# Row sums of a float32 tensor over its last axis

A Trainium2 kernel in Tile, and a series of changes to it. Each change is traced through the code, then its result is given.

The kernel sums 16384 rows of 1024 float32 values, laid out as 128 rows on each of 128 partitions. An 8-row load named "first" goes out from `nc.sync`; seven 16-row loads and four shorter `run_` loads go out from `nc.gpsimd` into three rotating buffers and `ends`, each load with its own semaphore. VectorE sums the first seven blocks with `vec` and counts them in `summed`, which a load into a reused buffer waits on; the last 16-row block and the last eight rows are shared between VectorE's `halves` and ScalarE's `act`. Two of those last rows arrive split: the left part is summed early and its sum is placed in `ends` beside the right part, and one more `halves` adds them. Most sums are stored early from `nc.scalar`, and the last 16 per partition from `nc.sync` after `done` and `acts`.

## The reference

~~~python
import numpy as np
def setup_inputs():
    batch, seq, dim = 32, 512, 1024
    return {
        "x": np.random.randn(batch, seq, dim).astype(np.float32),
    }
def reference(x: np.ndarray) -> np.ndarray:
    return np.sum(x, axis=-1).astype(np.float32)
import numpy as _np_drawn
_drawn = setup_inputs
def setup_inputs():
    _np_drawn.random.seed(184264718)
    return _drawn()
~~~

## The kernel

This version passes the check below.

~~~python
from contextlib import ExitStack
import concourse.bass as bass
import concourse.tile as tile
from concourse import mybir
from concourse._compat import with_exitstack
def issue_first_load_at_entry(nc):
    main, *rest = nc.main_func.blocks
    SP = mybir.EngineType.SP
    for block in rest:
        insts = list(block.instructions)
        at = next(
            (k for k, i in enumerate(insts) if isinstance(i, mybir.InstDMACopy) and i.engine == SP),
            None,
        )
        if at is None:
            continue
        load = insts.pop(at)
        assert not load.sync_info.on_wait
        block.instructions = insts
        entry = list(main.instructions)
        k = next(k for k, i in enumerate(entry) if isinstance(i, mybir.InstDrain) and i.engine == SP)
        main.instructions = entry[:k] + [load] + entry[k:]
        return
@with_exitstack
def kernel_body(
    ctx: ExitStack,
    tc: tile.TileContext,
    x: bass.AP,
    out: bass.AP,
):
    nc = tc.nc
    nc.at_finalize(issue_first_load_at_entry)
    tc.close()
    tc.compile()
    fp32 = mybir.dt.float32
    P = 128
    batch, seq, dim = x.shape
    rows = batch * seq
    J = rows // P
    BIG = 16
    x_r = x.flatten_outer_dims()
    out_r = out.rearrange("b s -> (b s)")
    ONE = BIG
    TWO = J - ONE
    def region(first, n):
        lo, hi = first * P, (first + n) * P
        return (
            x_r[lo:hi, :].rearrange("(p j) d -> p j d", j=n),
            out_r[lo:hi].rearrange("(p j) -> p j", j=n),
        )
    x_a, out_a = region(0, ONE)
    x_b, out_b = region(ONE, TWO)
    def rows_from(j, n):
        if j < ONE:
            return x_a[:, j : j + n, :]
        return x_b[:, j - ONE : j - ONE + n, :]
    last = J // BIG - 1
    tail = last * BIG
    FIRST = 8
    bufs = [
        ctx.enter_context(nc.sbuf_tensor(f"rows_{k}", [P, BIG * dim], fp32))
        for k in range(3)
    ]
    sums = ctx.enter_context(nc.sbuf_tensor("sums", [P, J], fp32))
    SIXTH, EIGHTH = 484, 774
    ends = ctx.enter_context(
        nc.sbuf_tensor("ends", [P, 2 * dim - SIXTH - EIGHTH + 4], fp32)
    )
    unread = [
        ctx.enter_context(nc.psum_tensor(f"unread_{k}", [P, dim], fp32)) for k in range(4)
    ]
    def semaphore(name):
        return ctx.enter_context(nc.semaphore(name=name))
    def block_of(t, a, n):
        return t[:, a * dim : (a + n) * dim].rearrange("p (n d) -> p n d", d=dim)
    def load(dst, src, k):
        sem = semaphore(f"load_{k}")
        if k == "first":
            nc.sync.dma_start(out=dst, in_=src).then_inc(sem, 16)
        else:
            nc.gpsimd.dma_start(out=dst, in_=src, single_packet=True).then_inc(sem, 16)
        return sem
    summed = semaphore("summed")
    def vec(j, block):
        n = block.shape[1]
        return nc.vector.tensor_reduce(
            out=sums[:, j : j + n],
            in_=block,
            axis=mybir.AxisListType.X,
            op=mybir.AluOpType.add,
        )
    def halves(dst, src):
        n = src.shape[-1] // 2
        return nc.vector.tensor_tensor_reduce(
            out=src[:, :n],
            in0=src[:, :n],
            in1=src[:, n:],
            scale=1.0,
            scalar=0.0,
            op0=mybir.AluOpType.add,
            op1=mybir.AluOpType.add,
            accum_out=dst,
        )
    acts = semaphore("acts")
    n_acts = 0
    def act(j, src, landed=None):
        nonlocal n_acts
        if landed is not None:
            nc.scalar.wait_ge(landed, 16)
        if n_acts >= len(unread):
            nc.scalar.wait_ge(acts, n_acts - len(unread) + 1)
        nc.scalar.activation(
            out=unread[n_acts % len(unread)][:, :],
            in_=src,
            func=mybir.ActivationFunctionType.Copy,
            accum_out=sums[:, j : j + 1],
        ).then_inc(acts, 1)
        n_acts += 1
    t = bufs[0]
    block = block_of(t, 0, FIRST)
    landed = load(block, rows_from(tail, FIRST), "first")
    loads = [(landed, tail, block)]
    for g in range(last):
        t = bufs[(1 + g) % 3]
        if g > 1:
            nc.gpsimd.wait_ge(summed, g - 1)
        block = block_of(t, 0, BIG)
        loads.append((load(block, rows_from(g * BIG, BIG), g), g * BIG, block))
    j = tail + FIRST
    t = bufs[(1 + last) % 3]
    rows5, left6 = block_of(t, 0, 5), t[:, 5 * dim : 5 * dim + SIXTH]
    c = 6 * dim
    row7, left8 = t[:, c : c + dim], t[:, c + dim : c + dim + EIGHTH]
    six = dim - SIXTH + 2
    whole6, whole8 = ends[:, :six], ends[:, six:]
    right6, right8 = whole6[:, 1:-1], whole8[:, 1:-1]
    nc.vector.memset(ends[:, six - 1 :: whole8.shape[-1]], 0.0)
    for landed, first, block in loads[:-1]:
        nc.vector.wait_ge(landed, 16)
        vec(first, block).then_inc(summed, 1)
    nc.gpsimd.wait_ge(summed, last - 1)
    line = rows_from(j, 8).rearrange("p n d -> p (n d)")
    runs = ((t[:, : 5 * dim + SIXTH], 0), (t[:, c : c + dim + EIGHTH], 6 * dim),
            (right6, 5 * dim + SIXTH), (right8, 7 * dim + EIGHTH))
    five, seventh, sixth, eighth = (
        load(dst, line[:, at : at + dst.shape[-1]], f"run_{k}")
        for k, (dst, at) in enumerate(runs)
    )
    def sum_of(row):
        return sums[:, j + row : j + row + 1]
    paired = semaphore("paired")
    carried = semaphore("carried")
    landed, first, block = loads[-1]
    n_pairs = 10
    nc.vector.wait_ge(landed, 16)
    for q in range(n_pairs):
        op = halves(sums[:, first + q : first + q + 1], block[:, q, :])
    op.then_inc(paired, 1)
    for q in range(n_pairs, BIG):
        act(first + q, block[:, q, :], landed if q == n_pairs else None)
    n_early = n_acts
    nc.vector.wait_ge(five, 16)
    halves(whole6[:, :1], left6).then_inc(carried, 1)
    for q in range(3):
        halves(sum_of(q), rows5[:, q, :])
    for q in range(3, 5):
        act(j + q, rows5[:, q, :], five if q == 3 else None)
    act(j + 6, row7, seventh)
    early = semaphore("early")
    nc.scalar.wait_ge(acts, n_early)
    nc.scalar.wait_ge(paired, 1)
    nc.scalar.wait_ge(seventh, 16)
    nc.scalar.dma_start(out=out_b[:, : TWO - BIG], in_=sums[:, ONE : J - BIG]).then_inc(early, 16)
    nc.scalar.dma_start(out=out_a, in_=sums[:, :ONE]).then_inc(early, 16)
    nc.scalar.wait_ge(early, 32)
    done = semaphore("done")
    nc.vector.wait_ge(seventh, 16)
    halves(whole8[:, :1], left8).then_inc(carried, 1)
    nc.vector.wait_ge(sixth, 16)
    nc.vector.wait_ge(carried, 1)
    halves(sum_of(5), whole6)
    nc.vector.wait_ge(eighth, 16)
    nc.vector.wait_ge(carried, 2)
    halves(sum_of(7), whole8).then_inc(done, 1)
    stored = semaphore("stored")
    nc.sync.wait_ge(done, 1)
    nc.sync.wait_ge(acts, n_acts)
    nc.sync.dma_start(out=out_b[:, TWO - BIG :], in_=sums[:, J - BIG :]).then_inc(stored, 16)
    nc.sync.wait_ge(stored, 16)
_INS = ['x']
_OUTS = [((32, 512), 'float32')]
def kernel(**inputs):
    import numpy as _np
    import concourse.bacc as _bacc
    import concourse.tile as _tile
    from concourse import mybir as _mybir
    from concourse.bass_utils import run_bass_kernel_spmd as _run
    nc = _bacc.Bacc("TRN2", target_bir_lowering=False, num_devices=1)
    arrays, args = {}, []
    for name in _INS:
        a = _np.ascontiguousarray(inputs[name])
        if a.dtype.kind in "iu":
            a = a.astype(_np.int64)
        arrays[f"in_{name}_dram"] = a
        args.append(nc.dram_tensor(f"in_{name}_dram", a.shape, _mybir.dt.from_np(a.dtype), kind="ExternalInput").ap())
    for i, (shape, dtype) in enumerate(_OUTS):
        dt = _mybir.dt.from_np(_np.dtype(dtype))
        args.append(nc.dram_tensor(f"out_{i}_dram", shape, dt, kind="ExternalOutput").ap())
    with _tile.TileContext(nc) as tc:
        kernel_body(tc, *args)
    r = _run(nc, [arrays], core_ids=[0])
    got = tuple(r.results[0][f"out_{i}_dram"] for i in range(len(_OUTS)))
    return got[0]
~~~

## The check

Each version is built for the chip and then run in the instruction-level simulator with its race detector on. The run must end, and the outputs must be finite and agree with the reference within bounds. A version can fail by a data race (a PSUM bank conflict among them), a semaphore race, a deadlock, NaN or inf, wrong values, a read of memory that it has not written, or a refusal by the build. The simulator fills memory that was never written with NaN and refuses most reads of bytes that still belong to an earlier tile. Tile gives a tile its slot at its first write; tiles of one tag take their slots in the order in which the code first writes them, while other ready work may be reordered; a deadlock over slots is found when the kernel is built.

## Change 1, to the kernel above

~~~diff
--- before.py
+++ after.py
@@ -57,15 +57,18 @@
     last = J // BIG - 1
     tail = last * BIG
     FIRST = 8
+    taken = (nc.sbuf_base + 31) // 32 * 32
+    ctx.enter_context(nc.sbuf_tensor("unused", [P, -taken % 4096], mybir.dt.uint8))
     bufs = [
         ctx.enter_context(nc.sbuf_tensor(f"rows_{k}", [P, BIG * dim], fp32))
         for k in range(3)
     ]
+    SIXTH, EIGHTH = 512, 768
+    PAD = 64
+    ends = ctx.enter_context(
+        nc.sbuf_tensor("ends", [P, 2 * (dim + PAD) - SIXTH - EIGHTH], fp32)
+    )
     sums = ctx.enter_context(nc.sbuf_tensor("sums", [P, J], fp32))
-    SIXTH, EIGHTH = 484, 774
-    ends = ctx.enter_context(
-        nc.sbuf_tensor("ends", [P, 2 * dim - SIXTH - EIGHTH + 4], fp32)
-    )
     unread = [
         ctx.enter_context(nc.psum_tensor(f"unread_{k}", [P, dim], fp32)) for k in range(4)
     ]
@@ -131,14 +134,16 @@
     rows5, left6 = block_of(t, 0, 5), t[:, 5 * dim : 5 * dim + SIXTH]
     c = 6 * dim
     row7, left8 = t[:, c : c + dim], t[:, c + dim : c + dim + EIGHTH]
-    six = dim - SIXTH + 2
-    whole6, whole8 = ends[:, :six], ends[:, six:]
-    right6, right8 = whole6[:, 1:-1], whole8[:, 1:-1]
-    nc.vector.memset(ends[:, six - 1 :: whole8.shape[-1]], 0.0)
+    n6, n8 = dim - SIXTH, dim - EIGHTH
+    right6, right8 = ends[:, :n6], ends[:, n6 + PAD : n6 + PAD + n8]
+    whole6, whole8 = ends[:, : n6 + 2], ends[:, n6 + PAD : n6 + PAD + n8 + 2]
+    left_sums = [w[:, -2:-1] for w in (whole6, whole8)]
+    for w in (whole6, whole8):
+        nc.vector.memset(w[:, -1:], 0.0)
     for landed, first, block in loads[:-1]:
         nc.vector.wait_ge(landed, 16)
         vec(first, block).then_inc(summed, 1)
-    nc.gpsimd.wait_ge(summed, last - 1)
+    nc.sync.wait_ge(summed, last - 1)
     line = rows_from(j, 8).rearrange("p n d -> p (n d)")
     runs = ((t[:, : 5 * dim + SIXTH], 0), (t[:, c : c + dim + EIGHTH], 6 * dim),
             (right6, 5 * dim + SIXTH), (right8, 7 * dim + EIGHTH))
@@ -160,7 +165,7 @@
         act(first + q, block[:, q, :], landed if q == n_pairs else None)
     n_early = n_acts
     nc.vector.wait_ge(five, 16)
-    halves(whole6[:, :1], left6).then_inc(carried, 1)
+    halves(left_sums[0], left6).then_inc(carried, 1)
     for q in range(3):
         halves(sum_of(q), rows5[:, q, :])
     for q in range(3, 5):
@@ -175,7 +180,7 @@
     nc.scalar.wait_ge(early, 32)
     done = semaphore("done")
     nc.vector.wait_ge(seventh, 16)
-    halves(whole8[:, :1], left8).then_inc(carried, 1)
+    halves(left_sums[1], left8).then_inc(carried, 1)
     nc.vector.wait_ge(sixth, 16)
     nc.vector.wait_ge(carried, 1)
     halves(sum_of(5), whole6)
~~~

The change pads and re-lays out `ends`, puts each left sum after its right part, and moves the `summed` wait before the `run_` loads from `nc.gpsimd` to `nc.sync`. Two things are to be checked: whether `whole6` and `whole8` hold exactly the right part, the left sum and a zero, and whether the `run_` loads into `t` start only after its earlier rows are summed.

`n6` is 512 and `n8` is 256, so `whole6` is columns 0 to 513 of `ends` and `whole8` columns 576 to 833, inside its 896. The `sixth` load fills 0 to 511, `left_sums[0]` is 512 and the memset takes 513; `whole8` splits alike at 832 and 833. The layout holds.

`load` sends all but `"first"` out on `nc.gpsimd`, the four `run_` loads included. The first two of these write `t`, which is `bufs[2]`, last filled by the load of g = 4. The last wait before them on that queue is `nc.gpsimd.wait_ge(summed, g - 1)` at g = 6, which asks for 5: the sums of `"first"` and g = 0 to 3. `nc.sync.wait_ge(summed, last - 1)` asks for 6 but holds only the SP queue.

So `run_0` can write columns 0 to 5631 of `rows_2` while the g = 4 load is still writing them, before `vec` reads them. The Trainium skill's page "DMA: Bandwidth & Descriptors" says that sharing a queue does not order two DMAs' writes. The two writes race.

Verdict: it fails with a data race.

Result: the version failed with a data race.

~~~text
RaceCondition: Single-core race (core 0)
WRITE(rows_2) without proper synchronization with prior op WRITE(rows_2) that updates load_4 to 16, but this WRITE only waited on load_4 >= 0. Both are SDMA packets (numbered per (queue, engine) ring, over the whole run, in the order their producers registered them): prior is packets on SWDGE queue 0 (qPoolDynamic) engines 0,1,2,3,4,5,6,7,8,9,10,11,12,13,14,15 (#4 on engine 0); current is packets on SWDGE queue 0 (qPoolDynamic) engines 0,1,2,3,4,5,6,7,8,9,10,11,12,13,14,15 (#7 on engine 0): same ring (engine 0), but no packet from #4 up to (not including) #7 carries DMB or WB, and a bit on the [cut]
[cut]
~~~

## Change 2, to the kernel above

~~~diff
--- before.py
+++ after.py
@@ -57,15 +57,18 @@
     last = J // BIG - 1
     tail = last * BIG
     FIRST = 8
+    taken = (nc.sbuf_base + 31) // 32 * 32
+    ctx.enter_context(nc.sbuf_tensor("unused", [P, -taken % 4096], mybir.dt.uint8))
     bufs = [
         ctx.enter_context(nc.sbuf_tensor(f"rows_{k}", [P, BIG * dim], fp32))
         for k in range(3)
     ]
+    SIXTH, EIGHTH = 512, 768
+    PAD = 64
+    ends = ctx.enter_context(
+        nc.sbuf_tensor("ends", [P, 2 * (dim + PAD) - SIXTH - EIGHTH], fp32)
+    )
     sums = ctx.enter_context(nc.sbuf_tensor("sums", [P, J], fp32))
-    SIXTH, EIGHTH = 484, 774
-    ends = ctx.enter_context(
-        nc.sbuf_tensor("ends", [P, 2 * dim - SIXTH - EIGHTH + 4], fp32)
-    )
     unread = [
         ctx.enter_context(nc.psum_tensor(f"unread_{k}", [P, dim], fp32)) for k in range(4)
     ]
@@ -75,10 +78,7 @@
         return t[:, a * dim : (a + n) * dim].rearrange("p (n d) -> p n d", d=dim)
     def load(dst, src, k):
         sem = semaphore(f"load_{k}")
-        if k == "first":
-            nc.sync.dma_start(out=dst, in_=src).then_inc(sem, 16)
-        else:
-            nc.gpsimd.dma_start(out=dst, in_=src, single_packet=True).then_inc(sem, 16)
+        nc.sync.dma_start(out=dst, in_=src).then_inc(sem, 16)
         return sem
     summed = semaphore("summed")
     def vec(j, block):
@@ -123,7 +123,7 @@
     for g in range(last):
         t = bufs[(1 + g) % 3]
         if g > 1:
-            nc.gpsimd.wait_ge(summed, g - 1)
+            nc.sync.wait_ge(summed, g - 1)
         block = block_of(t, 0, BIG)
         loads.append((load(block, rows_from(g * BIG, BIG), g), g * BIG, block))
     j = tail + FIRST
@@ -131,14 +131,16 @@
     rows5, left6 = block_of(t, 0, 5), t[:, 5 * dim : 5 * dim + SIXTH]
     c = 6 * dim
     row7, left8 = t[:, c : c + dim], t[:, c + dim : c + dim + EIGHTH]
-    six = dim - SIXTH + 2
-    whole6, whole8 = ends[:, :six], ends[:, six:]
-    right6, right8 = whole6[:, 1:-1], whole8[:, 1:-1]
-    nc.vector.memset(ends[:, six - 1 :: whole8.shape[-1]], 0.0)
+    n6, n8 = dim - SIXTH, dim - EIGHTH
+    right6, right8 = ends[:, :n6], ends[:, n6 + PAD : n6 + PAD + n8]
+    whole6, whole8 = ends[:, : n6 + 2], ends[:, n6 + PAD : n6 + PAD + n8 + 2]
+    left_sums = [w[:, -2:-1] for w in (whole6, whole8)]
+    for w in (whole6, whole8):
+        nc.vector.memset(w[:, -1:], 0.0)
     for landed, first, block in loads[:-1]:
         nc.vector.wait_ge(landed, 16)
         vec(first, block).then_inc(summed, 1)
-    nc.gpsimd.wait_ge(summed, last - 1)
+    nc.sync.wait_ge(summed, last - 1)
     line = rows_from(j, 8).rearrange("p n d -> p (n d)")
     runs = ((t[:, : 5 * dim + SIXTH], 0), (t[:, c : c + dim + EIGHTH], 6 * dim),
             (right6, 5 * dim + SIXTH), (right8, 7 * dim + EIGHTH))
@@ -160,7 +162,7 @@
         act(first + q, block[:, q, :], landed if q == n_pairs else None)
     n_early = n_acts
     nc.vector.wait_ge(five, 16)
-    halves(whole6[:, :1], left6).then_inc(carried, 1)
+    halves(left_sums[0], left6).then_inc(carried, 1)
     for q in range(3):
         halves(sum_of(q), rows5[:, q, :])
     for q in range(3, 5):
@@ -175,7 +177,7 @@
     nc.scalar.wait_ge(early, 32)
     done = semaphore("done")
     nc.vector.wait_ge(seventh, 16)
-    halves(whole8[:, :1], left8).then_inc(carried, 1)
+    halves(left_sums[1], left8).then_inc(carried, 1)
     nc.vector.wait_ge(sixth, 16)
     nc.vector.wait_ge(carried, 1)
     halves(sum_of(5), whole6)
~~~

The change issues every load and its `summed` waits from `nc.sync`, aligns the buffers with `unused`, and re-lays out `ends` with each left sum after its right part. Two things are to be checked: whether each load into a reused `bufs` entry follows the sum of its earlier rows, and whether every column of `whole6` and `whole8` is written once before its final `halves`.

`nc.sync` now carries both the loads and the waits, so each wait holds the load behind it. Load g goes to `bufs[(1 + g) % 3]`: g = 2 reuses the buffer of `"first"` and waits for `summed` at 1; g = 3 to 6 reuse those of g = 0 to 3 and wait for 2 to 5; the `run_` loads reuse that of g = 4 and wait for 6. VectorE raises `summed` once per `vec`, in the order of `loads`, after waiting for that load's own semaphore. Each count therefore means that the old rows have landed and been read. Each `vec` needs only loads issued before the wait it releases, so the queue moves on.

`whole6` is columns 0 to 513: the `sixth` load writes 0 to 511, `left_sums[0]` 512, the memset 513. `whole8` is 576 to 833, split at 832 and 833. The writers are disjoint. The final `halves` wait for `sixth` and `carried` at 1, then for `eighth` and `carried` at 2; the memsets head the same in-order vector queue, ahead of the `halves` whose increments `carried` counts.

Verdict: it passes the check.

Result: the version passed the check.

## Change 3, to the kernel above

~~~diff
--- before.py
+++ after.py
@@ -123,7 +123,7 @@
     for g in range(last):
         t = bufs[(1 + g) % 3]
         if g > 1:
-            nc.gpsimd.wait_ge(summed, g - 1)
+            nc.sync.wait_ge(summed, g - 1)
         block = block_of(t, 0, BIG)
         loads.append((load(block, rows_from(g * BIG, BIG), g), g * BIG, block))
     j = tail + FIRST
~~~

The change moves the `summed` wait inside the loop over `g` from `nc.gpsimd` to `nc.sync`, leaving the loads where they are. Two things are to be checked: whether each load with `g > 1` is held until `vec` has read the earlier rows in its `bufs` entry, and whether the `nc.sync` queue can pass the added waits and still reach the final store.

`load` issues every g load from `nc.gpsimd`, while the wait in front of it now sits on `nc.sync`, a separate instruction stream. The gpsimd queue has no wait left before the loads of g = 0 to 6; its first is `nc.gpsimd.wait_ge(summed, last - 1)`, after the loop. Loads g = 0 and 1 fill `bufs[1]` and `bufs[2]`. Load g = 2 fills `bufs[0]`, where `"first"` writes columns 0 to 8191 from the SP queue.

So load g = 2 waits neither for `load_first` nor for the first `vec`. The Trainium skill's page "DMA: Bandwidth & Descriptors" leaves only a completion semaphore to order two DMAs. Both writes to `rows_0` can be in flight together, and `vec` can sum the wrong rows. Loads g = 3 to 6 are equally unheld, but g = 2 is the first reuse that the queue issues.

The SP queue itself passes its five new waits: they ask for 1 to 5 and seven `vec` calls raise `summed` to 7. The run breaks on the race in `rows_0`.

Verdict: it fails with a data race.

Result: the version failed with a data race.

~~~text
RaceCondition: Single-core race (core 0)
WRITE(rows_0) without proper synchronization with prior op WRITE(rows_0) that updates load_first to 16, but this WRITE only waited on load_first >= 0. Both are SDMA packets (numbered per (queue, engine) ring, over the whole run, in the order their producers registered them): prior is packets on HWDGE queue of SP (qSPDynamicHW) engines 0,1,2,3,4,5,6,7,8,9,10,11,12,13,14,15 (#0 on engine 0); current is packets on SWDGE queue 0 (qPoolDynamic) engines 0,1,2,3,4,5,6,7,8,9,10,11,12,13,14,15 (#2 on engine 0): different DMA queues, and nothing but a waited semaphore orders packets across queues. Remed [cut]
[cut]
~~~

## Change 4, on top of change 2

~~~diff
--- before.py
+++ after.py
@@ -162,7 +162,7 @@
         act(first + q, block[:, q, :], landed if q == n_pairs else None)
     n_early = n_acts
     nc.vector.wait_ge(five, 16)
-    halves(left_sums[0], left6).then_inc(carried, 1)
+    halves(whole6[:, :1], left6).then_inc(carried, 1)
     for q in range(3):
         halves(sum_of(q), rows5[:, q, :])
     for q in range(3, 5):
~~~

The change writes the sum of `left6` to the first column of `whole6` instead of to `left_sums[0]`. Two things are to be checked: whether the column written is disjoint from the bytes that the `sixth` load puts in `right6`, and whether every column of `whole6` has been written when `halves(sum_of(5), whole6)` reads it.

`whole6[:, :1]` is column 0 of `ends`, and `right6` is `ends[:, :n6]`, columns 0 to 511, so the sum of `left6` goes to a column that the `sixth` load also writes. The only `run_` semaphore VectorE has waited on by then is `five`, which belongs to `run_0`; `nc.vector.wait_ge(sixth, 16)` stands further down the same queue. Both loads come from `nc.sync`, but the Trainium skill's page "DMA: Bandwidth & Descriptors" says that completion is not first-in, first-out per issuing engine, so `run_0` landing proves nothing about `run_2`.

The write of the sum and the load's write of column 0 are therefore unordered. If the load lands later the left sum is lost; if the sum lands later, element 512 of that row is lost.

Column 512 now has no writer at all: the load ends at 511 and the memset takes 513. `halves(sum_of(5), whole6)` would read it unwritten. That second fault comes later on the vector queue, behind the `sixth` and `carried` waits, so the race in `ends` is met first.

Verdict: it fails with a data race.

Result: the version failed with a data race.

~~~text
RaceCondition: Single-core race (core 0)
WRITE(ends) without proper synchronization with prior op WRITE(ends) that updates load_run_2 to 16, but this WRITE only waited on load_run_2 >= 0. The prior op is SDMA packets on HWDGE queue of SP (qSPDynamicHW) engines 0,1,2,3,4,5,6,7,8,9,10,11,12,13,14,15 (#10 on engine 0).
Prior Instruction I-115 :  SP DMACopy out=[dt.float32@ends_set:[[896, 128], [1, 512]]] in=[dt.float32@in_x_dram_set+2209280:[[114688, 128], [1, 512]]] queue=qSPDynamicHW mode=Copy oob_is_err=True cce_op=AluOpType.bypass single_packet=False ant_dge_precooked=True  update:S[load_run_2]+=16
[cut]
~~~

## Change 5, on top of change 2

~~~diff
--- before.py
+++ after.py
@@ -177,7 +177,7 @@
     nc.scalar.wait_ge(early, 32)
     done = semaphore("done")
     nc.vector.wait_ge(seventh, 16)
-    halves(left_sums[1], left8).then_inc(carried, 1)
+    halves(whole8[:, :1], left8).then_inc(carried, 1)
     nc.vector.wait_ge(sixth, 16)
     nc.vector.wait_ge(carried, 1)
     halves(sum_of(5), whole6)
~~~

The change writes the sum of `left8` to the first column of `whole8` instead of to `left_sums[1]`. Two things are to be checked: whether every column that `halves(sum_of(7), whole8)` reads has been written by then, and whether the write that increments `carried` touches no byte that the `eighth` load writes to `right8`.

`whole8` is columns 576 to 833 of `ends`, 258 columns that `halves(sum_of(7), whole8)` reads as 129 pairs. The `eighth` load fills 576 to 831 and the memset fills 833. Column 832, which is `left_sums[1]`, has lost its only writer, so that instruction would read it unwritten. It is the last one on the vector queue, however, and another fault lies ahead of it.

The changed `halves` puts its sum in `whole8[:, :1]`, column 576, which is also the first column of `right8`, the target of the `eighth` load. Before it, VectorE has waited for `five` and `seventh`, the semaphores of `run_0` and `run_1`. `nc.vector.wait_ge(eighth, 16)` comes only after `halves(sum_of(5), whole6)`. Each load has its own semaphore, and the Trainium skill's page "DMA: Bandwidth & Descriptors" gives no completion order among DMAs of one issuing engine.

So the sum and the `run_3` data reach column 576 in no fixed order, and one of them is lost. The two writes to `ends` race.

Verdict: it fails with a data race.

Result: the version failed with a data race.

~~~text
RaceCondition: Single-core race (core 0)
WRITE(ends) without proper synchronization with prior op WRITE(ends) that updates load_run_3 to 16, but this WRITE only waited on load_run_3 >= 0. The prior op is SDMA packets on HWDGE queue of SP (qSPDynamicHW) engines 0,1,2,3,4,5,6,7,8,9,10,11,12,13,14,15 (#11 on engine 0).
Prior Instruction I-116 :  SP DMACopy out=[dt.float32@ends_set+576:[[896, 128], [1, 256]]] in=[dt.float32@in_x_dram_set+2211584:[[114688, 128], [1, 256]]] queue=qSPDynamicHW mode=Copy oob_is_err=True cce_op=AluOpType.bypass single_packet=False ant_dge_precooked=True  update:S[load_run_3]+=16
[cut]
~~~
